# A change to a kernel

A Trainium2 kernel in raw Bass. Each change is traced through the code before it is run; then its result is given, and at the end why.

## The inputs

From the reference program:

~~~python
D_MODEL = 1024
BATCH = 1
SEQ = 512
DEPTH = 1
HEAD_DIM = 64
NSA_HEADS = 8
NSA_KV = 2
NSA_REP = NSA_HEADS // NSA_KV
RWKV_HEADS = 8
NSA_WIDTH = NSA_HEADS * HEAD_DIM
RWKV_WIDTH = RWKV_HEADS * HEAD_DIM
MIX_WIDTH = NSA_WIDTH + RWKV_WIDTH
KV_WIDTH = NSA_KV * HEAD_DIM
ROPE_DIM = HEAD_DIM // 4
ROPE_THETA = 500000.0
CMP_BLOCK = 32
CMP_STRIDE = 16
CMP_HIDDEN = 256
SEL_BLOCK = 64
SEL_TOPK = 8
WINDOW = 512
Q_BLOCK = 128
DECAY_RANK = 64
ICLR_RANK = 64
RWKV_SHIFT_WIDTH = 3 * RWKV_WIDTH + DECAY_RANK + ICLR_RANK
IN_SIZES = (NSA_WIDTH, KV_WIDTH, KV_WIDTH, KV_WIDTH, KV_WIDTH, KV_WIDTH, KV_WIDTH,
            3 * NSA_HEADS, NSA_WIDTH, RWKV_SHIFT_WIDTH, RWKV_WIDTH)
IN_WIDTH = sum(IN_SIZES)
SCALE = HEAD_DIM ** -0.5
RMS_EPS = 1e-6
GN_EPS = 64e-5
NEG_INF = -1e30
FORCE_BONUS = 1e3
DEPTH_2 = 2
CHUNK = 64
N_MIXERS = 2
MEM_LEN = 256
MEM_WIDTH = D_MODEL // 4
MEM_HEADS = 4
MEM_HEAD_DIM = MEM_WIDTH // MEM_HEADS
TOKEN_WIDTH = D_MODEL - MEM_WIDTH
GLA_HEADS = 4
def setup_inputs(seed=0):
    out = dict(first_inputs(seed))
    for name, value in second_inputs(seed + 1).items():
        if name != "x":
            out[name + "_2"] = value
    return out
def setup_inputs(seed=0):
    import zlib
    import numpy as np
    out = dict(_drawn_inputs(seed))
    spreads = {}
    factors = {'cmp_pos_k': 8.0,
     'decay_up': 8.0,
     'k_k': 3.784,
     'gn_b': 2.672,
     'mem_norm_2': 8.0,
     'gla_gate_b_2': 3.416,
     'gla_out_norm_2': 13.524,
     'mem_qk_norm_2': 8.0,
     'conv_b_2': 2.84}
    for name, (base, spread) in spreads.items():
        noise = np.random.default_rng([zlib.crc32(name.encode()), seed]).standard_normal(out[name].shape)
        drawn = base * np.exp(spread * noise) if base else spread * noise
        out[name] = __import__('jax').numpy.asarray(drawn.astype(out[name].dtype))
    for name, factor in factors.items():
        out[name] = (out[name] * factor).astype(out[name].dtype)
    return out
~~~

## The kernel

This version passes the check below. Parts that the changes do not touch are left out, as marked.

~~~python
import math
from contextlib import ExitStack
from dataclasses import dataclass
import numpy as np
import concourse.bass as bass
from concourse import mybir
F32 = mybir.dt.float32
F32R = mybir.dt.float32r
ACT = mybir.ActivationFunctionType
ALU = mybir.AluOpType
AX = mybir.AxisListType
P = 128
T = 512
TT = T // P
D = 1024
KD = D // P
SLAB = 256
HD = 64
EPS = 1e-6
# ... lines 20 to 26 left out
CMP_N, CMP_H, CMP_B, CMP_S = 31, 256, 32, 16
# ... lines 28 to 31 left out
MEM = 256
TW = 768
DH = 6
GH, GK, GV = 4, 96, 192
FF = 2816
FT = FF // P
RB = 32
LAM_INIT = 0.8 - 0.6 * math.exp(0.0)
REL = 640
# ... lines 41 to 47 left out
class Memory:
    def __init__(self, nc, stack, tag):
        self.nc, self.stack, self.tag = nc, stack, tag
    def sb(self, name, shape, dt=F32):
        return self.stack.enter_context(self.nc.sbuf_tensor(f"{self.tag}_{name}", shape, dt))
    def ps(self, name, shape):
        return self.stack.enter_context(self.nc.psum_tensor(f"{self.tag}_p_{name}", shape, F32))
    def sems(self, *names):
        got = [self.nc.alloc_semaphore(f"{self.tag}_{n}") for n in names]
        self.stack.callback(SPENT.extend, got)
        return got
class Shelf:
    def __init__(self, nc, tag, at):
        self.nc, self.tag, self.at = nc, tag, at
    def sb(self, name, shape, dt=F32):
        self.at = -(-self.at // 32) * 32
        t = self.nc.alloc_sbuf_tensor_at(f"{self.tag}_{name}", shape, dt, offset=self.at)
        self.at += 4 * math.prod(shape[1:])
        assert self.at <= TOP, (self.tag, name, self.at)
        return t
    def over(self, tag, at):
        return Shelf(self.nc, tag, at)
def sems(nc, tag, *names):
    got = [nc.alloc_semaphore(f"{tag}_{n}") for n in names]
    SPENT.extend(got)
    return got
# ... lines 74 to 89 left out
def spread(d, s):
    n = d + s
    return [(i + 1) * d // n > i * d // n for i in range(n)]
# ... lines 93 to 96 left out
        self.hi, self.lo = shelf.sb("whi", [P, SLOTS, TILE], F32R), shelf.sb("wlo", [P, SLOTS, TILE], F32R)
        self.s_in = sems(nc, tag, *(f"in{i}" for i in range(RAWS)))
        self.s_hi, self.s_lo, self.s_mm = sems(nc, tag, "whi", "wlo", "mm")
# ... lines 100 to 137 left out
    signals = ("sq", "nhi", "nlo", "sum", "ss", "ln", "rstd", "ct", "col")
    def __init__(self, nc, signals, i, k, x, gain, hi, lo, sq, sm, rstd, bank, s_x, x_at, s_free, free_at, col=None,
                 col_bank=None, cols=0, direct=False):
        self.direct = direct
        self.nc, self.i, self.k, self.x, self.gain, self.hi, self.lo = nc, i, k, x, gain, hi, lo
        self.sq, self.sm, self.rstd, self.bank = sq, sm, rstd, bank
        self.s_x, self.x_at, self.s_free, self.free_at = s_x, x_at, s_free, free_at
        self.col, self.col_bank, self.cols = col, col_bank, cols
        (self.s_sq, self.s_hi, self.s_lo, self.s_sum, self.s_ss, self.s_ln, self.s_rstd, self.s_ct, self.s_col) = signals
# ... lines 147 to 149 left out
    def pair(self, j):
        return self.hi[:, j, :], self.lo[:, j, :]
    def ready(self, pe, j):
        pe.wait_ge(self.s_lo, self.t0 + j + 1)
# ... lines 154 to 202 left out
                self.nc.tensor.matmul(self.bank[:, :], lhsT=self.k["ones"][:, :], rhs=self.sq[:, j % 2, :], start=(j == 0),
                                      stop=(j == KD - 1)).then_inc(self.s_sum if j < KD - 1 else self.s_ss, 1)
# ... lines 205 to 207 left out
            self.nc.tensor.matmul(self.bank[:, :], lhsT=self.k["ones"][:, :], rhs=self.sm[:, :], start=True, stop=True
                                  ).then_inc(self.s_ss, 1)
# ... lines 210 to 217 left out
    def sync(self, sp):
        return
        yield
class Rows:
    def __init__(self, nc, s_stop, i, ring, n0, tiles, banks, src, order, ready, x, outs, s_x):
        self.nc, self.ring, self.n0, self.tiles, self.banks = nc, ring, n0, tiles, banks
        self.src, self.order, self.ready, self.x, self.outs, self.s_x = src, order, ready, x, outs, s_x
        self.s_stop, self.stop0 = s_stop, 3 * i
# ... lines 226 to 256 left out
    def scalar(self, act, before):
        work = before()
        for q in range(4 * self.tiles):
            if q % 4:
                next(work, None)
            yield
    def gpsimd(self, pool):
        for i in range(self.tiles):
            self.ring.rest(pool, self.n0 + i + 3)
            for q in range(4):
                yield
    def sync(self, sp):
        for i in range(self.tiles):
            self.ring.load(sp, self.n0 + i + 6)
            for q in range(4):
                yield
# ... lines 273 to 285 left out
    signals = ("tp", "sc", "c0", "c1", "cv", "sg", "m", "mh", "ml")
    def __init__(self, nc, signals, s_stop, i, k, ring, n_up, n_down, norm, banks, x, s_x, taps, shelf):
        self.nc, self.k, self.i, self.ring, self.n_up, self.norm, self.banks, self.x = nc, k, i, ring, n_up, norm, banks, x
        self.m_hi, self.m_lo = shelf.sb("mhi", [P, FT, T], F32R), shelf.sb("mlo", [P, FT, T], F32R)
# ... lines 290 to 293 left out
        src = lambda kk: (self.m_hi[:, kk, :], self.m_lo[:, kk, :])
        ready = lambda pe, kk: pe.wait_ge(self.s_ml, self.t0 + kk + 1)
# ... lines 296 to 313 left out
        nc, ring, norm = self.nc, self.ring, self.norm
# ... lines 315 to 369 left out
        ring = self.ring
# ... lines 371 to 413 left out
        ring = self.ring
# ... lines 415 to 427 left out
RT_KK, RT_R, RT_K, RT_V, RT_WA, RT_GL, RT_MIX, RT_B, RT_BONUS, RT_TILES = 0, 4, 8, 12, 16, 17, 18, 20, 24, 28
CT_G, CT_Q, CT_KC, CT_VC, CT_KS, CT_KW, CT_GN, CT_TILES = 0, 4, 8, 9, 10, 11, 12, 16
# ... lines 430 to 433 left out
        at = lambda tag, where, name, shape: Shelf(nc, f"l1{tag}", where).sb(name, shape)
        self.ct = at("c", top, "ct", [P, CT_TILES, T])
        self.sq, self.eg = at("q", top, "sq", [P, 2, T]), at("e", top, "eg", [P, 4, T])
        self.sw = at("w", top + 2048 * CT_GN, "sw", [P, TT, 512])
        self.vt = at("c", top + 32768, "vt", [P, TT, 256])
# ... lines 439 to 452 left out
        self.rstd, self.col = f.sb("rstd", [P, T]), f.sb("col", [P, TT])
# ... lines 454 to 496 left out
        self.nc, self.k, self.m, self.b, self.hi, self.lo = nc, k, m, banks, hi, lo
# ... lines 498 to 530 left out
    def sync(self, sp):
        for what, n, i in self.order:
            if what == "hidden" and n == 0:
                sp.wait_ge(self.s_h, i + 1)
                self.load(sp, 1, i)
            yield
# ... lines 537 to 763 left out
        scale = 1.0 if n < 2 else HD ** -0.5
# ... lines 765 to 849 left out
class Recurrent:
# ... lines 851 to 871 left out
        self.nc, self.k, self.m, self.col, self.b, self.hi, self.lo, self.sparse = nc, k, m, col, banks, hi, lo, sparse
        self.s_in, self.projected = s_in, projected
# ... lines 874 to 878 left out
        (self.s_t, self.s_tc, self.s_p, self.s_pc, self.s_mb, self.s_lg, self.s_gc, self.s_dd, self.s_z, self.s_wv) = sems(
            nc, "rc", "t", "tc", "p", "pc", "mb", "g", "gc", "dd", "z", "w")
# ... lines 881 to 918 left out
                nc.tensor.matmul(b[n % 2][:, :], lhsT=k["ones"][0:1, :], rhs=m.w0[:, :], start=False, stop=True
                                 ).then_inc(self.s_w, 1)
# ... lines 921 to 1011 left out
        src = m.rt[:, (RT_V, RT_B, RT_K)[n // 4] + i, :]
# ... lines 1013 to 1024 left out
        src = m.rt[:, (RT_B if which == 0 else RT_K) + i, :]
# ... lines 1026 to 1035 left out
        m, lv, i = self.m, n // 4, n % 4
# ... lines 1037 to 1050 left out
        m, lv, i = self.m, n // 4, n % 4
# ... lines 1052 to 1076 left out
        nc, m, b, col = self.nc, self.m, self.b, self.col
# ... lines 1078 to 1148 left out
    def square(self, act, c):
        m = self.m
        act.wait_ge(self.s_cen, c + 1)
        if c >= 2:
            act.wait_ge(self.s_var, c - 1)
        self.nc.scalar.activation(m.ysq[:, c % 2, :, :], m.y[:, :, c, :], ACT.Square).then_inc(self.s_q, 1)
# ... lines 1155 to 1277 left out
        nc, m, col = self.nc, self.m, self.col
# ... lines 1279 to 1314 left out
    def masked(self, dve, n):
        m, lv, i = self.m, n // 4, n % 4
# ... lines 1317 to 1320 left out
        self.nc.vector.tensor_tensor(m.mb[:, n % 2, :, :], m.abk[:, 0, i, :, :], self.mask(lv), ALU.mult).then_inc(self.s_mb, 1)
    def update(self, dve, n):
        nc, m, lv, i = self.nc, self.m, n // 4, n % 4
        eye = m.small[:, 2, :].unsqueeze(1).broadcast_to([P, NCH, CH])
        if lv == 0:
# ... lines 1326 to 1328 left out
            nc.vector.tensor_tensor(m.z[:, i, :, :], m.g[:, n % 2, :, :], eye, ALU.add).then_inc(self.s_z, 1)
            return
        dve.wait_ge(self.s_dd, n - 3)
        if lv < self.levels - 1:
            nc.vector.tensor_tensor(m.z[:, i, :, :], self.b[2][:, :].rearrange("p (c t) -> p c t", t=CH), m.z[:, i, :, :], ALU.add
# ... lines 1334 to 1351 stand in the diff
        pe.wait_ge(self.s_lo, j + 1)
    def sync(self, sp):
        sp.dma_start(self.mem[:, :, :], self.k["mem"]).then_inc(self.i_mem, 16)
        yield
    def split(self, act, i):
# ... lines 1357 to 1367 stand in the diff
        self.split(act, 0)
        for j in range(4):
            nc.scalar.activation(self.sqm[:, j, :], self.mem[:, j, :], ACT.Square).then_inc(self.s_msq, 1)
        yield
        for j in range(4, KD):
            act.wait_ge(self.s_mss, j - 3)
            nc.scalar.activation(self.sqm[:, j % 4, :], self.mem[:, j, :], ACT.Square).then_inc(self.s_msq, 1)
        act.wait_ge(self.s_mss, KD)
        nc.scalar.activation(self.m_rstd[:, :], self.m_bank[:, 0:MEM], ACT.Ln, scale=1.0 / D, bias=self.k["eps"][:, 0:1]
                             ).then_inc(self.s_ln, 1)
        act.wait_ge(self.s_ln, 1)
        nc.scalar.activation(self.m_rstd[:, :], self.m_rstd[:, :], ACT.Exp, scale=-0.5).then_inc(self.s_r, 1)
        yield
        self.split(act, 1)
# ... lines 1382 to 1396 stand in the diff
            dve.wait_ge(self.s_hi, KD * i + j + 1)
            self.nc.vector.scalar_tensor_tensor(
                out=self.lo[:, KD * i + j, :], in0=self.mem[:, j, :], scalar=self.mem_gains[i][:, j:j + 1],
                in1=self.hi[:, KD * i + j, :].bitcast(F32), op0=ALU.mult, op1=ALU.subtract).then_inc(self.s_lo, 1)
    def vector(self, dve):
# ... lines 1402 to 1404 left out
        for i in range(2):
            q, g = self.k_gains[i]
            nc.vector.scalar_tensor_tensor(out=self.gain[:, i:i + 1], in0=q, scalar=HD ** -0.5, in1=g, op0=ALU.mult,
                                           op1=ALU.mult).then_inc(self.s_g, 1)
        yield
# ... lines 1410 to 1422 stand in the diff
    def tensor(self, pe):
        nc = self.nc
        yield
        pe.wait_ge(self.s_in, 4)
        for j in range(KD):
            pe.wait_ge(self.s_msq, j + 1)
            nc.tensor.matmul(self.m_bank[:, 0:MEM], lhsT=self.k["ones"][:, :], rhs=self.sqm[:, j % 4, :], start=(j == 0),
                             stop=(j == KD - 1)).then_inc(self.s_mss, 1)
        yield
        yield
        pe.wait_ge(self.s_r, 1)
        for t in range(2):
            mm = nc.tensor.matmul(self.col_bank[:, t:t + 1], lhsT=self.m_rstd[0:1, t * P:t * P + P],
# ... lines 1436 to 1461 stand in the diff
        k = self.k
        sp.dma_start(self.table[:, :], k["table"]).then_inc(self.i_t, 16)
# ... lines 1464 to 1514 stand in the diff
        dve.wait_ge(self.s_end, 1)
# ... lines 1516 to 1523 stand in the diff
    def gpsimd(self, pool):
        return
        yield
class MemoryKeys:
    n = 2
    def __init__(self, nc, tag, k, tiles, gain, s_in, at, s_g, sq, bank, bank_free, sq_free=None):
        self.sq_free = sq_free
        self.nc, self.k, self.tiles, self.gain, self.s_in, self.at, self.s_g = nc, k, tiles, gain, s_in, at, s_g
        self.sq, self.bank, self.bank_free = sq, bank, bank_free
        self.s_sq, self.s_ss, self.s_ln, self.s_r, self.s_out = sems(nc, tag, "sq", "ss", "ln", "r", "out")
    def scalar(self, act):
        nc, flat = self.nc, self.sq[:, :, :].rearrange("p j t -> p (j t)")
        act.wait_ge(self.s_in, self.at)
        if self.sq_free:
            act.wait_ge(*self.sq_free)
        nc.scalar.activation(self.sq[:, :, :], self.tiles[:, :, :], ACT.Square).then_inc(self.s_sq, 1)
        yield
        act.wait_ge(self.s_ss, 1)
        nc.scalar.activation(flat, self.bank[:, :], ACT.Ln, scale=1.0 / HD, bias=self.k["eps"][:, 0:1]).then_inc(self.s_ln, 1)
        act.wait_ge(self.s_ln, 1)
        nc.scalar.activation(flat, flat, ACT.Exp, scale=-0.5).then_inc(self.s_r, 1)
        yield
    def tensor(self, pe):
        yield
        pe.wait_ge(self.s_sq, 1)
        pe.wait_ge(*self.bank_free)
        self.nc.tensor.matmul(self.bank[:, :], lhsT=self.k["heads"][:, :], rhs=self.sq[:, :, :].rearrange("p j t -> p (j t)"),
                              start=True, stop=True).then_inc(self.s_ss, 1)
        yield
# ... lines 1553 to 1559 left out
    def gpsimd(self, pool):
        return
        yield
    def sync(self, sp):
        return
        yield
class MemoryAttention:
    steps = [(p, t) for p in range(2) for t in range(TT)]
    n = 2 + 8 + 3 + 2
    signals = ("sq", "ss", "ln", "rq", "s", "mx", "b", "e", "t", "pt", "o", "r", "c", "tr", "hi", "lo")
    def __init__(self, nc, signals, i, k, om_shelf, shelf, q, s_q, q_at, kt, s_k, k_at, vm, s_v, v_at, sq, sq_free, pr, pt, hi, lo, banks):
        self.sq_free, self.bank_free = sq_free, None
        self.nc, self.k, self.q, self.s_q, self.q_at = nc, k, q, s_q, q_at
        self.kt, self.s_k, self.k_at, self.vm, self.s_v, self.v_at = kt, s_k, k_at, vm, s_v, v_at
        self.sq, self.pr, self.pt, self.hi, self.lo = sq, pr, pt, hi, lo
# ... lines 1575 to 1704 left out
    def gpsimd(self, pool):
        return
        yield
    def sync(self, sp):
        return
        yield
class DiffAttention:
# ... lines 1712 to 1729 left out
        self.vt, self.s_v, self.v_at, self.bias, self.strip, self.lam = vt, s_v, v_at, bias, strip, lam
        self.sq, self.sc, self.pt, self.o, self.hi, self.lo = sq, sc, pt, o, hi, lo
# ... lines 1732 to 1736 left out
        self.ss, self.junk = shelf.sb("ss", [P, DH, TT]), shelf.sb("junk", [P, P])
# ... lines 1738 to 1753 left out
        nc, eps, done = self.nc, self.k["eps"][:, 0:1], h - 3
# ... lines 1755 to 1881 left out
    def keys(self, dve, h):
# ... lines 1883 to 1886 left out
    def vector(self, dve):
# ... lines 1888 to 1893 left out
        for what, n in self.order:
# ... lines 1895 to 1902 left out
            if what == "turn":
                dve.wait_ge(self.s_mhi, n + 1)
                nc.vector.scalar_tensor_tensor(out=self.lo[:, n, :], in0=self.b_t[:, :], scalar=self.og[:, 0:1],
                                               in1=self.hi[:, n, :].bitcast(F32), op0=ALU.mult, op1=ALU.subtract
# ... lines 1907 to 1909 left out
            yield
    def combine(self, dve, n):
        nc, N = self.nc, len(self.units)
        if n < N:
# ... lines 1914 to 1921 stand in the diff
                dve.wait_ge(self.s_g, h + 3)
            dve.wait_ge(self.s_s, n + 1)
            if n >= 3:
                dve.wait_ge(self.s_t, n - 2)
# ... lines 1926 to 1930 left out
            ins.then_inc(self.s_b, 1)
            dve.wait_ge(self.s_b, n + 1)
# ... lines 1933 to 1935 left out
        if 0 <= u < N:
            h, t = self.units[u]
            w = self.width(t)
            dve.wait_ge(self.s_e, 2 * u + 2)
# ... lines 1940 to 1955 left out
    def gpsimd(self, pool):
        return
        yield
    def sync(self, sp):
        for what, n in self.order:
            if what == "query" and 2 <= n < 5:
                sp.wait_ge(self.s_b, 4 * (n - 2) + 4)
                self.bias.fetch(sp, n + 1)
            yield
# ... lines 1965 to 1977 left out
class Projection:
    def __init__(self, nc, signals, ring, banks, nd=0, na=0, held=()):
        self.nc, self.ring, self.banks = nc, ring, banks
        self.s_evd, self.s_eva = signals
        self.jobs, self.held, self.turn, self.nd, self.na = [], dict(held), 0, nd, na
        self.seen = []
# ... lines 1984 to 1996 left out
        banks, waits = self.take(len(outs), (self.s_evd, self.nd))
# ... lines 1998 to 2000 left out
    def tokens(self, n, src, base, tiles, out, col):
        assert n % 2 == 0
        self.na += tiles
        banks, waits = self.take(tiles // 2, (self.s_eva, self.na))
        self.jobs.append(Job(n, 2, "tokens", banks, src, base, tiles, out, col, waits, self.fresh(src, base)))
        return self.na
    def tensor(self, pe):
        nc, ring = self.nc, self.ring
# ... lines 2009 to 2043 left out
    def vector(self, dve, guard, before=()):
# ... lines 2045 to 2055 left out
        sem, at, col = job.by
# ... lines 2057 to 2072 left out
    def gpsimd(self, pool):
        for job in self.jobs:
            for q in range(4 * job.count):
                if q == 0:
                    self.ring.rest(pool, job.n + 3)
                yield
    def sync(self, sp):
        for job in self.jobs:
            for q in range(4 * job.count):
                if q == 0:
                    self.ring.load(sp, job.n + 6)
                yield
class Stretch:
    def __init__(self, part, a, b):
        self.part, self.a, self.b, self.n = part, a, b, b - a
    def sync(self, sp):
        return self.part.sync(sp, self.a, self.b)
    def tensor(self, pe):
        return self.part.tensor(pe, self.a, self.b)
    def vector(self, dve):
        return self.part.vector(dve, self.a, self.b)
    def scalar(self, act):
        return self.part.scalar(act, self.a, self.b)
    def gpsimd(self, pool):
        return self.part.gpsimd(pool, self.a, self.b)
def gated_order():
    order = [("load", 0, 0), ("gates", 0, 0), ("silu", 0, 0), ("sums", 0, 0), ("decay", 0, 0), ("scores", 0, 0), ("turn", 0, 0)]
    after = {1: [0, 1, 2], 3: [3, 4, 5]}
# ... lines 2101 to 2118 left out
        self.vt, self.s_eva, self.v_at, self.r_at, self.hi, self.lo = vt, s_eva, v_at, r_at, hi, lo
        self.gated = gated
        self.Y, self.Z, self.X, self.W = banks
        self.banks, self.gain, self.norm, self.memory, self.begin = banks, gain, norm, memory, begin
# ... lines 2123 to 2131 left out
        s.at = max(s.at, t_over.at)
        self.sT, self.kdt = s.sb("sT", [P, 2, TT, P]), s.sb("kdt", [P, 2, TT, GK])
        self.ss, self.junk = s.sb("ss", [P, GH, TT]), small.sb("junk", [P, GV])
# ... lines 2135 to 2388 left out
C_ATT, C_FFN, C_MEM = 53, 61, 69
C_DQK, C_MQK, C_DON, C_GON = 101, 103, 107, 108
# ... lines 2391 to 2402 left out
    def __init__(self, *parts):
        self.parts = parts
    def sync(self, sp):
        for p in self.parts:
            yield from ticks(p.sync(sp), p.n)
    def tensor(self, pe):
        for p in self.parts:
            yield from ticks(p.tensor(pe), p.n)
    def vector(self, dve):
        for p in self.parts:
            yield from ticks(p.vector(dve), p.n)
    def scalar(self, act):
        for p in self.parts:
            yield from ticks(p.scalar(act), p.n)
    def gpsimd(self, pool):
        for p in self.parts:
            yield from ticks(p.gpsimd(pool), p.n)
# ... lines 2420 to 2443 left out
class Layer:
    def __init__(self, proj, rows, ff, slots=(), s_slot=None, opening=()):
        self.proj, self.rows, self.ff, self.slots, self.s_slot = proj, rows, ff, dict(slots), s_slot
        self.opening = opening
    def sync(self, sp):
        for p in (*self.opening, self.proj, *self.rows, self.ff):
            yield from p.sync(sp)
    def gpsimd(self, pool):
        for p in (*self.opening, self.proj, *self.rows, self.ff):
            yield from p.gpsimd(pool)
# ... lines 2454 to 2463 left out
    def vector(self, dve, before=()):
# ... lines 2465 to 2468 left out
        if self.opening:
            yield from self.opening[0].vector(dve, lambda: iter(()))
            yield from self.opening[1].vector(dve, lambda: self.opening[0].adds(dve))
            before = self.opening[1].adds(dve, 2)
# ... lines 2473 to 2483 left out
class TwoLayers:
    def __init__(self, one, two):
        self.one, self.two = one, two
    def sync(self, sp):
        yield from self.one.sync(sp)
        yield from self.two.sync(sp)
    def gpsimd(self, pool):
        yield from self.one.gpsimd(pool)
        yield from self.two.gpsimd(pool)
    def tensor(self, pe):
        yield from self.one.tensor(pe)
        yield from self.two.tensor(pe)
    def scalar(self, act):
        yield from self.one.scalar(act)
        yield from self.two.scalar(act)
    def vector(self, dve):
        yield from self.one.vector(dve)
        yield from self.two.vector(dve, self.one.ff.down[1].adds(dve, 2))
        yield from self.two.ff.down[1].adds(dve)
class Upper:
    def __init__(self, nc, c, k, a, col, x, banks, base):
# ... lines 2505 to 2512 left out
    def norm(self, i, gain, bank, s_x, x_at, free_at, col_bank=None, direct=False):
        c = self.c
        return Gained(self.nc, self.norms, i, self.k, self.x, self.col(gain), c.hi, c.lo, c.sq[:, 0:2, :], c.sm, c.rstd, bank,
                      s_x, x_at, self.ring.s_mm, free_at, None if col_bank is None else c.col, col_bank, i // 2, direct)
# ... lines 2517 to 2527 left out
def second_layer(u, kt1, vt1):
# ... lines 2529 to 2531 left out
    m_hi, m_lo = s.sb("mhi", [P, KD, T], F32R), s.sb("mlo", [P, KD, T], F32R)
    mem = Shelf(nc, "mem", mix_at)
    mem_hi, mem_lo = mem.sb("hi", [P, 2 * KD, MEM], F32R), mem.sb("lo", [P, 2 * KD, MEM], F32R)
    mq = s.sb("mq", [P, 2, T])
    qk_at = s.at
    qk, vt, strip = s.sb("qk", [P, 3, 2, T]), s.sb("vt", [P, TT, TW]), s.sb("strip", [P, 3, T])
    mem_in = Shelf(nc, "memin", qk_at).sb("x", [P, KD, MEM])
    kt, vm = s.sb("kt", [P, 2, MEM]), s.sb("vm", [P, 2, MEM])
# ... lines 2540 to 2543 left out
    sqm = Shelf(nc, "sqm", pt_at).sb("x", [P, 4, MEM])
    o_at = s.at
    o = s.sb("o", [P, 3, TT, P])
    pr = Shelf(nc, "pr", o_at).sb("x", [P, 3, 2, MEM])
# ... lines 2548 to 2562 stand in the diff
    at_k0 = proj.features(n0, opening, 0, MEM, [kt[:, j, :] for j in range(2)], row)
    at_v0 = proj.tokens(n0 + 2, opening, 0, 2, vm[:, :, :], mcol)
    at_k1 = proj.features(n1, opening, KD, MEM, [kt1[:, j, :] for j in range(2)], row)
    at_v1 = proj.tokens(n1 + 2, opening, KD, 2, vt1[:, :, :], mcol)
    row, tcol = (before.s_rstd, 1, c.rstd[:, :]), (before.s_col, 1, c.col)
    n = ring.add(a["w_diff"])
    q_at = proj.features(n, before, 0, T, [mq[:, j, :] for j in range(2)], row)
    n += 2
    qk_done, v_done, slots = [], [], {}
    for h in range(DH):
        for b in range(2):
            if h >= 3:
                slots[n] = h
# ... lines 2576 to 2590 stand in the diff
    src = lambda kk: (m_hi[:, kk, :], m_lo[:, kk, :])
    def ready(pe, kk):
        if kk >= 6:
            pe.wait_ge(memory.s_lo, kk - 5)
        else:
            pe.wait_ge(attention.s_mlo, kk + 1)
    rows = u.output(2, a["w_out20"], src, OUT_ORDER, ready, (banks[0:4], S))
# ... lines 2598 to 2608 stand in the diff
    return Layer(proj, rows, ff, slots, attention.s_s, first), side, plan, bias.begin, (keys[1].s_out, 1), at_v1
def third_layer(u, low, kt1, vt1, keys, at_v1):
    nc, k, a, col, x, banks, c, ring = u.nc, u.k, u.a, u.col, u.x, u.banks, u.c, u.ring
    s = Shelf(nc, "l3", c.at)
    la_over = Shelf(nc, "l3la", c.at + 3 * 4 * T)
    m_hi, m_lo = s.sb("mhi", [P, KD, T], F32R), s.sb("mlo", [P, KD, T], F32R)
    qk, vt = s.sb("qk", [P, 2 * GH, T]), s.sb("vt", [P, TT, TW])
    over = Shelf(nc, "l3s", s.at)
    mem = Shelf(nc, "l3m", s.at)
    mq, pr, pt = mem.sb("mq", [P, 2, T]), mem.sb("pr", [P, 3, 2, MEM]), mem.sb("pt", [P, 2, T])
    s.at += 4 * (2 * (NCH - 1) * GV + TT * 2 * GV)
    D4, S = banks[4:8], banks[0:4]
    done = low.ff.down[1].n0 + low.ff.down[1].tiles
    before = u.norm(2, C_ATT + 24, S[0], u.s_x, lambda j: 16 + j + 1, low.ff.down[0].n0, S[3][:, 292:296])
    proj = Projection(nc, u.evac, ring, D4, low.proj.nd, low.proj.na, {b: (u.s_x, 20) for b in range(4)})
    row, tcol = (before.s_rstd, 3, c.rstd[:, :]), (before.s_col, 2, c.col)
# ... lines 2625 to 2628 left out
    def pair(h):
        return [qk[:, h, :], qk[:, GH + h, :]]
# ... lines 2631 to 2658 left out
    src = lambda kk: (m_hi[:, kk, :], m_lo[:, kk, :])
    def ready(pe, kk):
        if kk >= 6:
            pe.wait_ge(memory.s_lo, 2 + kk - 5)
        else:
            pe.wait_ge(gla.s_mlo, kk + 1)
# ... lines 2665 to 2668 left out
    plan = [1] * 20 + spread(2 * FT - 20, 4)
# ... lines 2670 to 2681 left out
def upper_layers(nc, m, c, k, a, col, x, kt1, vt1, out, base):
    c.ring.limit = 10 ** 6
    u = Upper(nc, c, k, a, col, x, [m.ps(f"bank{i}", [P, 512]) for i in range(8)], base)
    low, side, plan, begin, keys, at_v1 = second_layer(u, kt1, vt1)
# ... lines 2686 to 2698 left out
    def __init__(self, nc, k, a, x, cols):
        self.nc, self.k, self.a, self.x, self.cols = nc, k, a, x, cols
        self.i_cols, self.i_ident, self.i_causal, self.i_heads, self.s_ones = sems(nc, "all", "cols", "ident", "causal", "heads",
                                                                                 "ones")
        self.i_x = list(sems(nc, "all", *(f"x{j}" for j in range(KD))))
# ... lines 2704 to 2712 left out
    def vector(self, dve):
        self.nc.vector.memset(self.k["ones"][:, :], 1.0)
        for i, v in enumerate((EPS, GN_EPS, 16 * math.log(2.0), 1.0)):
            ins = self.nc.vector.memset(self.k["eps"][:, i:i + 1], v)
        ins.then_inc(self.s_ones, 1)
        dve.wait_ge(self.i_cols, 16)
    def scalar(self, act):
        act.wait_ge(self.i_cols, 16)
        act.wait_ge(self.s_ones, 1)
    def tensor(self, pe):
        pe.wait_ge(self.s_ones, 1)
# ... lines 2724 to 2838 left out
        def col(i, n=8):
            return cols[:, i:i + n]
# ... lines 2841 to 2850 left out
def shape_constants():
# ... lines 2852 to 2887 left out
    end = np.arange(32) * CMP_S + CMP_B - 1
# ... lines 2889 to 2896 left out
    bucket = np.where(rel > 0, 16, 0) + np.where(n < 8, n, np.minimum(large, 15))
# ... lines 2898 to 2915 left out
def lay_out(a):
# ... lines 2917 to 2942 left out
    x["lora"] = np.concatenate([a["decay_up"][0], a["iclr_up"][0]], 0)
    x["w0"] = a["decay_w0"][0][None]
    x["mem"] = a["mem_2"][0].T.reshape(KD, P, MEM).transpose(1, 0, 2)
    x["table"] = a["rel_bias_2"]
    x["lam"] = a["diff_lambda_2"][0].reshape(1, 4 * HD)
# ... lines 2948 to 2954 stand in the diff
    both = lambda h: head(0, h) + head(kq, h)
    gate = lambda j: [r(2 * kq + TW + P * j, 2 * kq + TW + P * j + P)]
    value = lambda i: [r(2 * kq + 256 * i, 2 * kq + 256 * i + 256)]
    gla = both(0) + [r(2 * kq + 2 * TW + 16, 2 * kq + 2 * TW + 16 + 256)] + value(0) + sum((gate(j) for j in range(4)), [])
    gla += both(1) + value(1) + both(2) + value(2) + both(3) + gate(4) + gate(5)
# ... lines 2960 to 2983 left out
~~~

## The check

Each version is built for the chip and then run in the instruction-level simulator with its race detector on. The run must end, and the outputs must be finite and agree with the reference within bounds. A version can fail by a data race, a semaphore race, a deadlock, NaN or inf, wrong values, a read of memory that it has not written, or a refusal by the build. The simulator fills memory that was never written with NaN and refuses most reads of bytes that still belong to an earlier tile.

## Change 1, to the kernel above

~~~diff
--- before.py
+++ after.py
@@ -1334,18 +1334,16 @@
                                     ).then_inc(self.s_z, 1)
         nc.vector.tensor_tensor(m.w[:, i, :, :], self.b[3][:, :].rearrange("p (c t) -> p c t", t=CH), m.w[:, i, :, :], ALU.add
                                 ).then_inc(self.s_wv, 1)
-class Opening:
-    n = 13
-    def __init__(self, nc, tag, k, x, final, mem_gains, mem, m_hi, m_lo, sq, sqm, rstd, m_rstd, m_col, bank, m_bank, col_bank,
-                 k_gains, gain, s_in):
-        self.nc, self.k, self.x, self.final, self.mem_gains = nc, k, x, final, mem_gains
-        self.mem, self.hi, self.lo, self.sq, self.sqm = mem, m_hi, m_lo, sq, sqm
-        self.rstd, self.m_rstd, self.m_col = rstd, m_rstd, m_col
-        self.bank, self.m_bank, self.col_bank = bank, m_bank, col_bank
+class MemoryNorm:
+    n = 4
+    def __init__(self, nc, tag, k, mem_gains, mem, m_hi, m_lo, sqm, m_rstd, m_col, m_bank, col_bank, k_gains, gain, s_in):
+        self.nc, self.k, self.mem_gains = nc, k, mem_gains
+        self.mem, self.hi, self.lo, self.sqm = mem, m_hi, m_lo, sqm
+        self.m_rstd, self.m_col = m_rstd, m_col
+        self.m_bank, self.col_bank = m_bank, col_bank
         self.k_gains, self.gain, self.s_in = k_gains, gain, s_in
-        (self.i_mem, self.s_sq, self.s_ss, self.s_hi, self.s_lo, self.s_msq, self.s_mss, self.s_ln, self.s_r, self.s_ct,
-         self.s_col, self.s_x, self.s_g) = sems(nc, tag, "imem", "sq", "ss", "hi", "lo", "msq", "mss", "ln", "r", "ct", "col",
-                                                "x", "g")
+        (self.i_mem, self.s_hi, self.s_lo, self.s_msq, self.s_mss, self.s_ln, self.s_r, self.s_ct, self.s_col,
+         self.s_g) = sems(nc, tag, "imem", "hi", "lo", "msq", "mss", "ln", "r", "ct", "col", "g")
     def pair(self, j):
         return self.hi[:, j, :], self.lo[:, j, :]
     def ready(self, pe, j):
@@ -1357,11 +1355,6 @@
         for j in range(KD):
             self.nc.scalar.activation(self.hi[:, KD * i + j, :], self.mem[:, j, :], ACT.Copy,
                                       scale=self.mem_gains[i][:, j:j + 1]).then_inc(self.s_hi, 1)
-    def square(self, act, j):
-        act.wait_ge(self.s_in, j + 1)
-        if j >= 2:
-            act.wait_ge(self.s_ss, j - 1)
-        self.nc.scalar.activation(self.sq[:, j % 2, :], self.x[:, j, :], ACT.Square).then_inc(self.s_sq, 1)
     def scalar(self, act):
         nc = self.nc
         act.wait_ge(self.i_mem, 16)
@@ -1382,15 +1375,6 @@
         yield
         act.wait_ge(self.s_ct, 1)
         nc.scalar.activation(self.m_col[:, :], self.col_bank[:, 0:2], ACT.Copy).then_inc(self.s_col, 1)
-        yield
-        for j in range(KD):
-            self.square(act, j)
-            yield
-        act.wait_ge(self.s_ss, KD)
-        nc.scalar.activation(self.rstd[:, :], self.bank[:, :], ACT.Ln, scale=1.0 / D, bias=self.k["eps"][:, 0:1]
-                             ).then_inc(self.s_ln, 1)
-        act.wait_ge(self.s_ln, 2)
-        nc.scalar.activation(self.rstd[:, :], self.rstd[:, :], ACT.Exp, scale=-0.5).then_inc(self.s_r, 1)
         yield
     def low(self, dve, i):
         for j in range(KD):
@@ -1410,13 +1394,6 @@
         self.low(dve, 1)
         yield
         yield
-        for j in range(KD):
-            yield
-        dve.wait_ge(self.s_r, 2)
-        for j in range(KD):
-            nc.vector.scalar_tensor_tensor(out=self.x[:, j, :], in0=self.x[:, j, :], scalar=self.final[:, j:j + 1],
-                                           in1=self.rstd[:, :], op0=ALU.mult, op1=ALU.mult).then_inc(self.s_x, 1)
-        yield
     def gpsimd(self, pool):
         return
         yield
@@ -1436,26 +1413,116 @@
                                   rhs=self.k["ones"][0:1, 0:1], start=True, stop=True)
         mm.then_inc(self.s_ct, 1)
         yield
+class JoinedNorm:
+    n = KD + 2 + 4
+    def __init__(self, nc, tag, signals, k, x, final, gain, both, tiny, hi, lo, sq, sq1, r1, rstd, banks, col, col_bank, s_x,
+                 s_free, free_at):
+        self.nc, self.k, self.x, self.final, self.gain, self.both, self.tiny = nc, k, x, final, gain, both, tiny
+        self.hi, self.lo, self.sq, self.sq1, self.r1, self.rstd, self.banks = hi, lo, sq, sq1, r1, rstd, banks
+        self.col, self.col_bank, self.s_x, self.s_free, self.free_at = col, col_bank, s_x, s_free, free_at
+        (self.s_sq, self.s_hi, self.s_lo, self.s_sum, self.s_ss, self.s_ln, self.s_rstd, self.s_ct, self.s_col) = signals
+        self.s_both, self.s_sq1, self.s_sum1, self.s_t, self.s_l1, self.s_r1, self.s_xn = sems(
+            nc, tag, "both", "sq1", "sum1", "t", "l1", "r1", "xn")
+    def pair(self, j):
+        return self.hi[:, j, :], self.lo[:, j, :]
+    def ready(self, pe, j):
+        pe.wait_ge(self.s_lo, j + 1)
+    def scalar(self, act):
+        nc = self.nc
         for j in range(KD):
+            if j == KD // 2:
+                act.wait_ge(self.s_both, 2)
+                act.wait_ge(self.s_free, self.free_at)
+            act.wait_ge(self.s_x, j + 1)
+            if j >= KD // 2:
+                for i in (2 * j - KD, 2 * j - KD + 1):
+                    nc.scalar.activation(self.hi[:, i, :], self.x[:, i, :], ACT.Copy, scale=self.both[:, i:i + 1]
+                                         ).then_inc(self.s_hi, 1)
+            if j >= 2:
+                act.wait_ge(self.s_sum1, j - 1)
+            nc.scalar.activation(self.sq1[:, j % 2, :], self.x[:, j, :], ACT.Square).then_inc(self.s_sq1, 1)
+            if j >= 2:
+                act.wait_ge(self.s_sum, j - 1)
+            nc.scalar.activation(self.sq[:, j % 2, :], self.x[:, j, :], ACT.Square, scale=self.final[:, j:j + 1]
+                                 ).then_inc(self.s_sq, 1)
+            yield
+        act.wait_ge(self.s_t, 2)
+        nc.scalar.activation(self.rstd[:, :], self.rstd[:, :], ACT.Ln, scale=1.0 / D, bias=self.tiny[:, 0:1]
+                             ).then_inc(self.s_ln, 1)
+        nc.scalar.activation(self.r1[:, :], self.banks[0][:, :], ACT.Ln, scale=1.0 / D, bias=self.k["eps"][:, 0:1]
+                             ).then_inc(self.s_l1, 1)
+        act.wait_ge(self.s_ln, 1)
+        nc.scalar.activation(self.rstd[:, :], self.rstd[:, :], ACT.Exp, scale=-0.5).then_inc(self.s_rstd, 1)
+        act.wait_ge(self.s_l1, 1)
+        nc.scalar.activation(self.r1[:, :], self.r1[:, :], ACT.Exp, scale=-0.5).then_inc(self.s_r1, 1)
+        yield
+        act.wait_ge(self.s_ct, 1)
+        nc.scalar.activation(self.col[:, :], self.col_bank, ACT.Copy).then_inc(self.s_col, 1)
+        yield
+    def vector(self, dve):
+        nc = self.nc
+        nc.vector.tensor_tensor(self.both[:, :], self.final, self.gain, ALU.mult).then_inc(self.s_both, 1)
+        nc.vector.memset(self.tiny[:, :], EPS * EPS).then_inc(self.s_both, 1)
+        dve.wait_ge(self.s_both, 2)
+        for j in range(KD):
+            if j >= KD // 2:
+                for i in (2 * j - KD, 2 * j - KD + 1):
+                    dve.wait_ge(self.s_hi, i + 1)
+                    nc.vector.scalar_tensor_tensor(out=self.lo[:, i, :], in0=self.x[:, i, :], scalar=self.both[:, i:i + 1],
+                                                   in1=self.hi[:, i, :].bitcast(F32), op0=ALU.mult, op1=ALU.subtract
+                                                   ).then_inc(self.s_lo, 1)
+            yield
+        dve.wait_ge(self.s_sum1, KD)
+        nc.vector.tensor_scalar(self.r1[:, :], self.banks[0][:, :], EPS, None, ALU.mult).then_inc(self.s_t, 1)
+        dve.wait_ge(self.s_t, 1)
+        dve.wait_ge(self.s_ss, 1)
+        nc.vector.tensor_tensor(self.rstd[:, :], self.banks[1][:, :], self.r1[:, :], ALU.add).then_inc(self.s_t, 1)
+        yield
+        yield
+        dve.wait_ge(self.s_r1, 1)
+        for j in range(KD):
+            nc.vector.scalar_tensor_tensor(out=self.x[:, j, :], in0=self.x[:, j, :], scalar=self.final[:, j:j + 1],
+                                           in1=self.r1[:, :], op0=ALU.mult, op1=ALU.mult).then_inc(self.s_xn, 1)
+            if j == KD - 1:
+                dve.wait_ge(self.s_xn, KD)
+            if j % 2:
+                yield
+    def gpsimd(self, pool):
+        return
+        yield
+    def sync(self, sp):
+        return
+        yield
+    def tensor(self, pe):
+        nc = self.nc
+        for j in range(KD):
+            pe.wait_ge(self.s_sq1, j + 1)
+            nc.tensor.matmul(self.banks[0][:, :], lhsT=self.k["ones"][:, :], rhs=self.sq1[:, j % 2, :], start=(j == 0),
+                             stop=(j == KD - 1)).then_inc(self.s_sum1, 1)
             pe.wait_ge(self.s_sq, j + 1)
-            nc.tensor.matmul(self.bank[:, :], lhsT=self.k["ones"][:, :], rhs=self.sq[:, j % 2, :], start=(j == 0),
-                             stop=(j == KD - 1)).then_inc(self.s_ss, 1)
-            yield
+            nc.tensor.matmul(self.banks[1][:, :], lhsT=self.k["ones"][:, :], rhs=self.sq[:, j % 2, :], start=(j == 0),
+                             stop=(j == KD - 1)).then_inc(self.s_sum if j < KD - 1 else self.s_ss, 1)
+            yield
+        yield
+        pe.wait_ge(self.s_rstd, 1)
+        for t in range(TT):
+            mm = nc.tensor.matmul(self.col_bank[:, t:t + 1], lhsT=self.rstd[0:1, t * P:t * P + P],
+                                  rhs=self.k["ones"][0:1, 0:1], start=True, stop=True)
+        mm.then_inc(self.s_ct, 1)
         yield
 class Bias:
-    n = DH + 3
+    n = 4
     def __init__(self, nc, tag, k, shelf, strip, lam, banks, small, banks_free):
         self.nc, self.k, self.strip, self.lam = nc, k, strip, lam
         self.table, self.bucket = shelf.sb("table", [RB, DH]), shelf.sb("bucket", [RB, REL])
-        self.row, self.lv = shelf.sb("row", [P, 2, REL]), shelf.sb("lv", [1, 2, 2, HD])
-        self.spread = shelf.sb("spread", [RB, DH, P])
+        self.row, self.lv = shelf.sb("row", [DH, REL]), shelf.sb("lv", [1, 2, 2, HD])
         self.prod, self.dot = shelf.sb("prod", [1, 2, HD]), shelf.sb("dot", [1, 2])
         self.e = shelf.sb("e", [P, 2])
         self.line = nc.dram_tensor("bias_line", (DH, P, REL), F32, kind="Internal").ap()
         self.ps, self.pl, self.banks_free = banks, small, banks_free
-        (self.i_t, self.i_b, self.i_l, self.s_b, self.s_row, l0, l1, self.s_d, self.s_pl, self.s_e, self.s_end,
-         self.s_sp) = sems(nc, tag, "it", "ib", "il", "b", "row", "line0", "line1", "d", "pl", "e", "end", "spread")
-        self.s_line = [l0, l1]
+        (self.i_t, self.i_b, self.i_l, self.s_b, self.s_row, self.s_d, self.s_pl, self.s_e, self.s_end) = sems(
+            nc, tag, "it", "ib", "il", "b", "row", "d", "pl", "e", "end")
+        self.s_line = sems(nc, tag, *(f"line{h}" for h in range(DH)))
         self.s_strip = sems(nc, tag, *(f"strip{h}" for h in range(DH)))
         self.parts = ((0, 512), (512, REL))
     def begin(self, sp):
@@ -1464,51 +1531,44 @@
         sp.dma_start(self.bucket[:, :], k["bucket"]).then_inc(self.i_b, 16)
         sp.dma_start(self.lv[:, :, :, :].rearrange("p a b d -> p (a b d)"), k["lam"]).then_inc(self.i_l, 16)
     def put(self, sp, h):
-        sp.wait_ge(self.s_row, 2 * h + 2)
-        sp.dma_start(self.line[h, :, :], self.row[:, h % 2, :]).then_inc(self.s_line[h % 2], 16)
+        src = self.row[h:h + 1, :].unsqueeze(1).broadcast_to([1, P, REL])
+        sp.dma_start(self.line[h:h + 1, :, :], src).then_inc(self.s_line[h], 16)
     def fetch(self, sp, h):
-        sp.wait_ge(self.s_line[h % 2], 16 * (h // 2) + 16)
+        sp.wait_ge(self.s_line[h], 16)
         src = bass.AP(tensor=self.line.tensor, offset=h * P * REL + P - 1, ap=[[REL - 1, P], [1, T]])
         sp.dma_start(self.strip[:, h % 3, :], src).then_inc(self.s_strip[h], 16)
     def sync(self, sp):
         yield
-        for h in range(DH + 2):
-            if h >= 1 and h - 1 < DH:
-                self.put(sp, h - 1)
-            if 3 <= h < 6:
-                self.fetch(sp, h - 3)
-            yield
+        sp.wait_ge(self.s_row, 2)
+        for h in range(DH):
+            self.put(sp, h)
+        yield
+        yield
+        for h in range(3):
+            self.fetch(sp, h)
+        yield
     def tensor(self, pe):
+        pe.wait_ge(self.i_t, 16)
         pe.wait_ge(self.i_b, 16)
-        pe.wait_ge(self.s_sp, 1)
         pe.wait_ge(*self.banks_free)
-        for h in range(DH):
-            for n, (a, b) in enumerate(self.parts):
-                if h >= 1:
-                    pe.wait_ge(self.s_row, 2 * h - 1 + n)
-                self.nc.tensor.matmul(self.ps[n][:, 0:b - a], lhsT=self.spread[:, h, :], rhs=self.bucket[:, a:b],
-                                      start=True, stop=True).then_inc(self.s_b, 1)
-            yield
+        for n, (a, b) in enumerate(self.parts):
+            self.nc.tensor.matmul(self.ps[n][0:DH, 0:b - a], lhsT=self.table[:, :], rhs=self.bucket[:, a:b],
+                                  start=True, stop=True).then_inc(self.s_b, 1)
+        yield
         pe.wait_ge(self.s_d, 2)
         self.nc.tensor.matmul(self.pl, lhsT=self.k["ones"][0:1, :], rhs=self.dot[:, :],
                               start=True, stop=True).then_inc(self.s_pl, 1)
         yield
     def vector(self, dve):
         nc, lv, lam = self.nc, self.lv, self.lam
-        dve.wait_ge(self.i_t, 16)
-        nc.vector.tensor_copy(self.spread[:, :, :], self.table[:, :].unsqueeze(2).broadcast_to([RB, DH, P])
-                              ).then_inc(self.s_sp, 1)
         dve.wait_ge(self.i_l, 16)
         nc.vector.tensor_tensor(self.prod[:, :, :], lv[:, :, 0, :], lv[:, :, 1, :], ALU.mult).then_inc(self.s_d, 1)
         dve.wait_ge(self.s_d, 1)
         nc.vector.tensor_reduce(self.dot[:, :], self.prod[:, :, :], AX.X, ALU.add).then_inc(self.s_d, 1)
-        for h in range(DH):
-            for n, (a, b) in enumerate(self.parts):
-                dve.wait_ge(self.s_b, 2 * h + n + 1)
-                if h >= 2:
-                    dve.wait_ge(self.s_line[h % 2], 16 * (h // 2))
-                nc.vector.tensor_copy(self.row[:, h % 2, a:b], self.ps[n][:, 0:b - a]).then_inc(self.s_row, 1)
-            yield
+        yield
+        for n, (a, b) in enumerate(self.parts):
+            dve.wait_ge(self.s_b, n + 1)
+            nc.vector.tensor_copy(self.row[:, a:b], self.ps[n][0:DH, 0:b - a]).then_inc(self.s_row, 1)
         yield
         dve.wait_ge(self.s_e, 1)
         nc.vector.tensor_tensor(lam[:, :], self.e[:, 1:2], self.e[:, 0:1], ALU.subtract).then_inc(self.s_end, 1)
@@ -1516,8 +1576,7 @@
         nc.vector.tensor_scalar(lam[:, :], lam[:, :], -LAM_INIT, None, ALU.add).then_inc(self.s_end, 1)
         yield
     def scalar(self, act):
-        for h in range(DH):
-            yield
+        yield
         act.wait_ge(self.s_pl, 1)
         self.nc.scalar.activation(self.e[:, :], self.pl, ACT.Exp).then_inc(self.s_e, 1)
         yield
@@ -1914,8 +1973,8 @@
             h, t = self.units[n]
             w = self.width(t)
             if n == 0:
-                for i in range(2):
-                    dve.wait_ge(self.bias.s_line[i], 16 * (DH // 2))
+                for i in range(DH):
+                    dve.wait_ge(self.bias.s_line[i], 16)
             if t == 0:
                 dve.wait_ge(self.bias.s_strip[h], 16)
                 nc.vector.memset(self.strip[0:64, h % 3, T - 64:T], NEG).then_inc(self.s_g, 1)
@@ -2548,15 +2607,17 @@
     m_rstd, m_col, k_gain, lam = s.sb("mrstd", [P, MEM]), s.sb("mcol", [P, 2]), s.sb("kgain", [P, 2]), s.sb("lam", [P, 1])
     D4, S = banks[0:4], banks[4:8]
     sqb = s.sb("sqb", [P, 2, T])[:, :, :]
+    both, tiny = s.sb("both", [P, KD]), s.sb("tiny", [P, 1])
     first = u.output(0, None, lambda kk: (c.hi[:, kk, :], c.lo[:, kk, :]), list(range(KD)), lambda pe, kk: None, (S, D4))
-    opening = Opening(nc, "op", k, x, col(C_FINAL), [col(C_MEM), col(C_MEM + 24)], mem_in, mem_hi, mem_lo, c.sq, sqm, c.rstd,
-                      m_rstd, m_col, S[0], S[2], S[3][:, 288:290], [(col(C_MQK, 1), col(C_MQK + 1, 1)),
-                                                                   (col(C_MQK + 2, 1), col(C_MQK + 3, 1))], k_gain,
-                      u.s_x)
-    before = u.norm(0, C_ATT, S[1], opening.s_x, lambda j: j + 1, u.base + 8, S[3][:, 292:296], True)
+    opening = MemoryNorm(nc, "op", k, [col(C_MEM), col(C_MEM + 24)], mem_in, mem_hi, mem_lo, sqm, m_rstd, m_col, S[2],
+                         S[3][:, 288:290], [(col(C_MQK, 1), col(C_MQK + 1, 1)), (col(C_MQK + 2, 1), col(C_MQK + 3, 1))], k_gain,
+                         u.s_x)
+    before = JoinedNorm(nc, "jn", u.norms, k, x, col(C_FINAL), col(C_ATT), both, tiny, c.hi, c.lo, c.sq[:, 0:2, :], sqb, c.sm,
+                        c.rstd, S[0:2], c.col, S[3][:, 292:296], u.s_x, ring.s_mm, u.base + 8)
     bias = Bias(nc, "bias", k, Shelf(nc, "bi", sc_at), strip, lam, S[0:2], S[3][:, 296:298],
                 (before.s_col, 1))
     proj = Projection(nc, u.evac, ring, D4, held={b: (u.s_x, 8) for b in range(4)})
+    proj.turn = 2
     n0 = ring.add(a["w_mem0"])
     n1 = ring.add(a["w_mem1"])
     row, mcol = (opening.s_r, 1, m_rstd[:, :]), (opening.s_col, 1, m_col)
@@ -2576,15 +2637,16 @@
             at = proj.features(n, before, 0, T, [qk[:, h % 3, b, :]], row)
             n += 1
         qk_done.append(at)
-        if h % 2 == 0:
-            v = proj.tokens(n, before, 0, TT, vt[:, :, P * h:P * h + 2 * P], tcol)
+        if h % 2:
+            v = proj.tokens(n, before, 0, TT, vt[:, :, P * (h - 1):P * (h + 1)], tcol)
             v_done += [v, v]
             n += 2
     attention = DiffAttention(nc, "da", k, s, qk, proj.s_evd, qk_done, vt, proj.s_eva, v_done, bias, strip, lam, sqb, sc, pt, o,
                               m_hi, m_lo, S, (col(C_DQK, 1), col(C_DQK + 1, 1)), col(C_DON, 1))
     keys = [MemoryKeys(nc, f"mk{i}", k, t, k_gain[:, i:i + 1], proj.s_evd, at, opening.s_g,
                        sqb.rearrange("p j (b t) -> p (j b) t", b=2)[:, 0:2, :], S[2], free)
-            for i, (t, at, free) in enumerate(((kt, at_k0, (opening.s_ln, 1)), (kt1, at_k1, None)))]
+            for i, (t, at, free) in enumerate(((kt, at_k0, (opening.s_r, 1)), (kt1, at_k1, None)))]
+    keys[0].sq_free = (before.s_sum1, KD)
     keys[1].bank_free, keys[1].sq_free = (keys[0].s_ln, 1), (keys[0].s_out, 1)
     memory = MemoryAttention(nc, u.mem_signals, 0, k, Shelf(nc, "om", c.sq_at), s, mq, proj.s_evd, q_at, kt, keys[0].s_out, 1,
                              vm, proj.s_eva, at_v0, sqb, (keys[1].s_out, 1), pr, pt, m_hi[:, 6:8, :], m_lo[:, 6:8, :], S)
@@ -2598,11 +2660,13 @@
     after = u.norm(1, C_FFN, banks[4], u.s_x, lambda j: 8 + j + 1, rows[0].n0)
     ff = u.feed_forward(0, after, banks)
     side = [opening, before, bias, *keys, memory, attention, after]
-    plan = [0] + [1] * 16 + [1] * 6 + spread(10, 7)
-    plan += [1, 0] * 4 + [0] + spread(26, 8)
-    plan += [1] * 9 + [0] + [1] * 3 + [0]
-    plan += spread(4, 13) + spread(18, 15) + [0, 1, 0, 1, 0]
-    plan += spread(10, 6) + spread(14, 6) + spread(10, 7) + spread(14, 7) + spread(12, 22) + [1] * 2
+    plan = [0] + [1] * 22 + [0] + [1] * 2 + [0] + [1] + [0] + [1, 0] * 4 + [1] * 3
+    plan += [1] * 3 + [0, 1] * 4 + [1] + [0]
+    plan += [1] * 6 + [0] + [1, 0] * 4 + spread(6, 4) + spread(6, 2) + [1] * 2
+    plan += [1] * 4 + [0] + [1] * 2 + [0] + [1] * 4 + spread(14, 15)
+    plan += [1] * 4 + [0, 1, 0, 1, 0, 1]
+    plan += spread(13, 6) + spread(8, 6) + spread(16, 7) + spread(8, 7)
+    plan += [1, 1, 0, 1, 1, 0] + [1] * 4 + [0, 1, 0, 1, 0] + spread(8, 17) + [1] * 2
     plan += [1] * 5 + spread(8, 4) + [1] * 3
     plan += [1, 0] * 4 + [1] * 4 + [0] + [1] * 2 + [0]
     plan += [1] * (8 * FT - 10) + [1] * (2 * FT)
@@ -2948,7 +3012,7 @@
     diff = [r(3 * TW, 3 * TW + 256)]
     for h in range(DH):
         diff += [r(P * h, P * h + P), r(TW + P * h, TW + P * h + P)]
-        diff += [r(2 * TW + P * h, 2 * TW + P * h + 2 * P)] if h % 2 == 0 else []
+        diff += [r(2 * TW + P * (h - 1), 2 * TW + P * (h + 1))] if h % 2 else []
     x["w_diff"] = tiles(a["w_in_diff_2"][0], np.concatenate(diff))
     kq = GH * GK
     head = lambda b, h: [r(b + GK * h, b + GK * h + GK), r(2 * kq + 2 * TW, 2 * kq + 2 * TW + 16) if b + h == 0 else z(16), z(16)]
~~~

### Trace

1. The hunks, in order.
- `Opening` becomes `MemoryNorm`, n=4. It loses the x squares, the rstd of x, the rescale of x, and semaphores `sq`, `ss`, `x`.
- New `JoinedNorm`, n=14. It uses S[0], S[1], S[3][:, 292:296], c.hi, c.lo, c.sq, sqb, c.sm, c.rstd, `both` and `tiny`.
- `Bias`, n=4. `row` is [6, 640], one matmul per part, six `s_line` semaphores, `spread` gone.
- `combine` waits for six lines.
- `second_layer`: operands, `proj.turn = 2`, V jobs after odd heads, `keys[0]` waits, and a new plan.
- `lay_out` moves the V columns.

2. Algebra. The old chain scales x by final·r1, then norms with gain. The second variance is mean(x²f²)·r1² + EPS, and 1/r1² = S1/D + EPS. The joined factor is therefore 1/sqrt((S2 + EPS·S1)/D + EPS²). The code forms `EPS`·banks[0], adds banks[1], then takes Ln with scale 1/D and bias `EPS * EPS`. This matches, and hi/lo carry x·final·gain through `both`.

3. Does the j=0 matmul into S[1] overwrite the projection output for x[1]? `JoinedNorm` itself only waits for `s_x` ≥ 1 through ACT. Earlier on the PE queue, however, `MemoryNorm.tensor` has `pe.wait_ge(self.s_in, 4)` with `s_in` = `u.s_x`. `first` uses (S, D4), so the four S banks are read by then. That inherited wait closes it.

4. Square rings. At j=2 ACT waits `s_sum1` ≥ 1 and `s_sum` ≥ 1; at j=7 it waits for 6 and 6. `s_sum` reaches 7 and the last increment goes to `s_ss`, so neither wait is short. PE takes `s_sq1` then `s_sq`, in the order ACT makes them. No cycle.

5. hi/lo. ACT at j=4 waits for `s_both` 2 and for ring `s_mm` ≥ base+8, so the eight tiles that read c.hi/c.lo are finished. j=4 makes chunks 0 and 1; j=7 makes 6 and 7. Chunk i ≤ j, so x[i] is already summed. DVE waits `s_hi` i+1 before reading hi. Final counts are 8 and 8, fitting absolute waits for norm 0.

6. r1 in c.sm. DVE writes it (`s_t` 1), waits, and reads it into rstd (`s_t` 2). ACT starts only at `s_t` ≥ 2, so its read of S[0] meets no DVE read and its write of r1 follows DVE's read. Each Exp waits for its Ln through `s_ln` and `s_l1`. The rescale of x waits for `s_r1`, after every ACT read of x; DVE's own lo reads are complete because `s_t` follows them in its FIFO. The final `s_xn` wait of 8 covers later adds to x.

7. Plan. With `spread(d, s)` giving d ones, a one is a dense tick and a zero a side tick. The new sides before attention are 4+4+4+2+4+4+2+2+15 = 41, equal to 4+14+4+2+2+15. Dense ticks to the end of projection are 144 (32 + 28 tiles × 4), and rows end at 176. Attention receives 3+26+2+3+17 = 51 sides, the same as before (3+6+6+7+7+22). Totals agree.

8. Could DVE block on `s_hi` before making its own x adds? The old plan put DVE's `s_r` wait after dense tick 36, needing all eight adds by then. The new j=4 stands after 35 and needs only x[4]; j=5 stands after 36. The pacing of `adds(dve, 2)` is left out. At one per tick, x[4] is made at tick 33. PE waits for `s_x` 8 at tick 33, but ACT through j=6 needs only sums made before that. No cycle shows.

9. Banks afterwards. `MemoryNorm.s_ln` now counts 1; `keys[0]` takes S[2] at `s_r` 1, after the Ln read. sqb[:, 0] is reused after `s_sum1` ≥ 8. Bias takes S[0:2] at `s_col` 1. ACT has waited `s_l1` before that, and DVE's S[1] read is behind `s_t` 2. The S[3] column copies are also finished.

10. Bias matmul. lhsT is table [32, 6] and rhs is bucket, so the output is [6, 512] and [6, 128]. Row h is the head's bias line. `self.row[h:h + 1, :].unsqueeze(1).broadcast_to([1, P, REL])` keeps the partition in dim 0 and repeats only the source. The Trainium skill's DMA page allows a source to repeat. SP waits for `s_row` 2, and row is never rewritten until `combine` has waited 16 on all six lines. `fetch` waits for its own line; heads 3 to 5 are still fetched by attention.

11. Bias ticks: PE makes `s_b` in tick 1, DVE copies in 2 and SP puts in 2; PE makes `s_pl` in 2, ACT Exp is in 2 and DVE uses it in 3. No side waits for a later one. `table` is guarded by `i_t` on PE, and DVE waits for `i_l`.

12. V move. The jobs pair heads (0,1), (2,3), (4,5) at P*(h-1), and `lay_out` emits the same columns after odd h. `v_done` still has six entries. The first V ends at dense 96; attention sides 1 to 4 come by 95, and side 5 after 97. Does unit 0's value product fall later than side 4? `order` is left out, so this stays open, though a pipeline with scores, exp and transposes first makes it likely.

13. Slot reuse. Head 3's jobs now run at 105–112 instead of 113–120, and head 5's at 129–136 instead of 137–144. Their evacuations wait for attention scores of heads 0 and 2. New sides are 9 by tick 108 and 22 by 132. Head 4 kept its ticks with slightly more sides. Whether nine sides cover head 0 rests on the unseen order; no printed line makes a cycle.

14. Space and semaphores. `both` and `tiny` add 64 padded bytes, while Bias's shelf shrinks. Semaphores go from 31 to 38 in these parts. Neither total can be formed from the printed lines. om at c.sq_at may cover c.sm, but memory attention follows keys outputs, which DVE makes after `s_xn` 8.

15. Weighing. No fault was found in data order, banks, formulas or counts. The riskiest new access is the early write of S[1], closed by the PE's `s_in` 4 wait. What remains is a possible deadlock from the tighter attention/projection interleave. The forecast is a pass.

Verdict before the run: it passes the check (chance of passing: 72 in 100).

### Result

The version passed the check. It also gave the right result on a Trainium2 chip.

## Why change 1 passed

A near version failed with a data race:

~~~text
PsumBankConflict: PSUM bank conflict (core 0): PE WRITE(b_p_bank7) and the earlier Activation READ(b_p_bank7) both use PSUM bank 7, partitions 0-31, and nothing orders them: the earlier instruction is Activation instruction #312 and engine PE is only synchronized with Activation instructions through #311.
Prior Instruction I-15867 : ACT Activation wait:S[n_ct]>=1 out=[dt.float32@b_col_58_set:[[4, 128], [1, 4]]] in=[dt.float32@b_p_bank7_set+292:[[512, 128], [1, 4]], 0, 1, 0] func=ActivationFunctionType.Copy  update:S[n_col]++1
[cut]
~~~

From that version to this one:

~~~diff
--- before.py
+++ after.py
@@ -2616,6 +2616,7 @@
                         c.rstd, S[0:2], c.col, S[3][:, 292:296], u.s_x, ring.s_mm, u.base + 8)
     bias = Bias(nc, "bias", k, Shelf(nc, "bi", sc_at), strip, lam, S[0:2], S[3][:, 296:298],
-                (before.s_r1, 1))
+                (before.s_col, 1))
     proj = Projection(nc, u.evac, ring, D4, held={b: (u.s_x, 8) for b in range(4)})
+    proj.turn = 2
     n0 = ring.add(a["w_mem0"])
     n1 = ring.add(a["w_mem1"])
@@ -2665,5 +2666,6 @@
     plan += [1] * 4 + [0] + [1] * 2 + [0] + [1] * 4 + spread(14, 15)
     plan += [1] * 4 + [0, 1, 0, 1, 0, 1]
-    plan += spread(13, 6) + spread(8, 6) + spread(16, 7) + spread(8, 7) + spread(20, 22) + [1] * 2
+    plan += spread(13, 6) + spread(8, 6) + spread(16, 7) + spread(8, 7)
+    plan += [1, 1, 0, 1, 1, 0] + [1] * 4 + [0, 1, 0, 1, 0] + spread(8, 17) + [1] * 2
     plan += [1] * 5 + spread(8, 4) + [1] * 3
     plan += [1, 0] * 4 + [1] * 4 + [0] + [1] * 2 + [0]
~~~

The easiest place to break was bank 7, `S[3]`. ACT copies `self.col_bank`, columns `292:296`, into `c.col`. The lambda matmul of `Bias` then writes columns `296:298` of the same bank. The columns are disjoint, but the message counts bank and partitions. The PSUM skill page likewise says that two engines collide per bank and 32-partition quadrant, whatever the columns.

The lambda matmul itself waits only for `s_d`. Its order after ACT comes from `pe.wait_ge(*self.banks_free)` earlier on the PE queue, here `(before.s_col, 1)`, which the column copy itself raises.

The near version passed `(before.s_r1, 1)`. In `JoinedNorm.scalar` the increment of `s_r1` is on the Exp of `self.r1`, just before the column copy. That fits "only synchronized with Activation instructions through #311" while the read is #312. The message does not name the PE writer, so the lambda matmul is the likely one. Waiting on `s_col` covers that Exp as well, since ACT is strict FIFO, so S[0] and S[1] stay safe too. The near version also lacked `proj.turn = 2` and had another plan tail; neither supplies this ordering. The near version on a chip: not run.

The trace in hindsight. The forecast was right. Step 9 decided it: Bias enters at `s_col` 1, so "The S[3] column copies are also finished". It did not single out the lambda matmul sharing that bank, and step 15 named the S[1] write as riskiest instead. One clause of step 8 is false: ACT's square at j=6 waits for `s_sum1` and `s_sum` of 5, and PE makes the fifth sums at the side tick after dense tick 35, behind its own wait at tick 33. The step's finding stands, because the hi copies at j=6 precede those waits and at one add per tick x[7] is made at tick 36, before DVE reaches j=6 after tick 37. Recounted and correct: 41 sides before attention, 51 for attention, 144 and 176 dense ticks, nine sides by tick 108, 22 by 132, semaphores 31 to 38. Steps 8, 12, 13 and 14 rested on left-out lines (`adds`, `order`, the totals of space and semaphores). The pass settles for this build that no deadlock arises there and that the space and semaphores suffice.

To carry over. When a norm is rewritten with several outputs and the next part reuses a column range of its PSUM bank, check that the semaphore passed as bank-free covers the last ACT read of that bank, as one raised by that read or by a later activation on ACT does, because disjoint columns of one bank and quadrant still conflict.
